# A change to a kernel

A Trainium2 kernel in raw Bass. Each change is traced through the code before it is run; then its result is given, and at the end why.

## The inputs

From the reference program:

~~~python
D_MODEL = 1024
BATCH = 1
SEQ = 1024
DEPTH = 1
CHUNK = 64
D_MIX = D_MODEL
D_CONV = D_MIX // 2
CONV_GROUPS = 8
CONV_WIDTH = 31
HEAD_DIM = 64
N_HEADS = (D_MIX - D_CONV) // HEAD_DIM
N_KV = 2
GROUP = N_HEADS // N_KV
WINDOW = 128
WINDOW_CHUNKS = WINDOW // CHUNK
IN_COLS = 2 * D_CONV + N_HEADS * HEAD_DIM + 2 * N_KV * HEAD_DIM
N_EXPERTS = 32
TOP_K = 4
D_FF = D_MODEL
SWIGLU_LIMIT = 7.0
SWIGLU_ALPHA = 1.702
EXPERT_BLOCK = 128
EPS = 1e-5
kernel_name = "hybrid_conformer_swa_sink_moe_block"
_drawn_inputs = setup_inputs
def setup_inputs(seed: int = 0) -> dict:
    key = jax.random.key(seed)
    ks = jax.random.split(key, 20)
    f32 = jnp.float32
    nrm = lambda k, shape, s: jax.random.normal(k, shape, f32) * s
    return {
        "x": nrm(ks[0], (BATCH, SEQ, D_MODEL), 1.0),
        "norm1_g": 1.0 + nrm(ks[1], (D_MODEL,), 0.02),
        "w_in": nrm(ks[2], (D_MODEL, IN_COLS), D_MODEL ** -0.5),
        "conv_w": nrm(ks[3], (CONV_WIDTH, D_CONV), CONV_WIDTH ** -0.5),
        "conv_b": nrm(ks[4], (D_CONV,), 0.02),
        "conv_ln_g": 1.0 + nrm(ks[5], (D_CONV,), 0.02),
        "conv_ln_b": nrm(ks[6], (D_CONV,), 0.02),
        "q_norm_g": 1.0 + nrm(ks[7], (HEAD_DIM,), 0.02),
        "k_norm_g": 1.0 + nrm(ks[8], (HEAD_DIM,), 0.02),
        "sinks": nrm(ks[9], (N_HEADS,), 1.0),
        "w_out": nrm(ks[10], (D_MIX, D_MODEL), D_MIX ** -0.5),
        "norm2_g": 1.0 + nrm(ks[11], (D_MODEL,), 0.02),
        "router_w": nrm(ks[12], (D_MODEL, N_EXPERTS), D_MODEL ** -0.5),
        "router_b": nrm(ks[13], (N_EXPERTS,), 0.01),
        "w1": nrm(ks[14], (N_EXPERTS, D_MODEL, 2 * D_FF), D_MODEL ** -0.5),
        "b1": nrm(ks[15], (N_EXPERTS, 2 * D_FF), 0.02),
        "w2": nrm(ks[16], (N_EXPERTS, D_FF, D_MODEL), D_FF ** -0.5),
        "b2": nrm(ks[17], (N_EXPERTS, D_MODEL), 0.02),
    }
def setup_inputs(seed=0):
    import zlib
    import numpy as np
    out = dict(_drawn_inputs(seed))
    spreads = {}
    factors = {'q_norm_g': 6.055, 'k_norm_g': 3.577, 'sinks': 4.121, 'b1': 5.498, 'b2': 6.289}
    for name, (base, spread) in spreads.items():
        noise = np.random.default_rng([zlib.crc32(name.encode()), seed]).standard_normal(out[name].shape)
        drawn = base * np.exp(spread * noise) if base else spread * noise
        out[name] = __import__('jax').numpy.asarray(drawn.astype(out[name].dtype))
    for name, factor in factors.items():
        out[name] = (out[name] * factor).astype(out[name].dtype)
    return out
~~~

## The kernel

This version passes the check below. Parts that the changes do not touch are left out, as marked.

~~~python
from contextlib import ExitStack
import numpy as np
import concourse.bass as bass
from concourse import mybir
P = 128
SEQ, D = 1024, 1024
NT = SEQ // P
KD = D // P
D_CONV, WIDTH = 512, 31
CT = D_CONV // P
PAD = WIDTH - 1
HD, NH, NKV = 64, 8, 2
GROUP = NH // NKV
QKV = NH * HD + 2 * NKV * HD
CHUNK = 64
WIN = 3 * CHUNK
# ... lines 17 to 23 stand in the diff
NEG = -1.0e30
HALF = 512
def hybrid_block(nc, x, norm1_g, w_in, conv_w, conv_b, conv_ln_g, conv_ln_b, q_norm_g, k_norm_g, sinks,
# ... lines 27 to 32 left out
    rows_d = nc.dram_tensor("token_rows", [SEQ, ROW], f32, kind="Internal").ap()
    with ExitStack() as ctx:
        ctx.enter_context(nc.allow_non_contiguous_dma(reason="small constants"))
        def sb(name, shape, dt=f32):
            return ctx.enter_context(nc.sbuf_tensor(name, shape, dt))
        def sem(name):
            return ctx.enter_context(nc.semaphore(name))
        KW = 256
        arena = sb("arena", [P, 184 * KW + 192])
# ... lines 42 to 61 left out
        zeros = part(140, D)[0:2, :]
# ... lines 63 to 67 left out
        S = part(9.5, NH, WIN)
# ... lines 69 to 80 left out
        vrow = part(112, 2, ROW)
        zT = part(128, CT, PAD + SEQ)
# ... lines 83 to 96 left out
        b2_sb = part(140, D)[0:NE, :]
        rln = part(96, 2, HALF)
        ident = sb("ident", [P, P])
# ... lines 100 to 108 left out
        cols = sb("cols", [P, 32 + CT * WIDTH])
        b1T = sb("b1T", [P, NE * 2 * MT])
# ... lines 111 to 117 stand in the diff
        nmx = sb("nmx", [P, NH])
        sd = sb("sd", [P, NH])
# ... lines 120 to 130 left out
        GT = sb("GT", [NE, P])
        Mb = sb("Mb", [P, NT, NE], bf16)
        Mf = sb("Mf", [P, NT, NE])
# ... lines 134 to 145 left out
        idf = sb("idf", [P, 4])
        idx_next = sb("idx_next", [P, 2], i32)
# ... lines 148 to 152 left out
            return cols[:, c:c + 1]
        bank = [ctx.enter_context(nc.psum_tensor(f"bank{b}", [P, HALF], f32)) for b in range(8)]
# ... lines 155 to 161 stand in the diff
        glu_mm, glu_ev, z_ready = sem("glu_mm"), sem("glu_ev"), sem("z_ready")
        q_mm, kv_mm, q_ev, kv_ev = sem("q_mm"), sem("kv_mm"), sem("q_ev"), sem("kv_ev")
        hss, hrs, qn_ready = sem("hss"), sem("hrs"), sem("qn_ready")
        qt_mm, qt_ev, s_mm, s_ev = sem("qt_mm"), sem("qt_ev"), sem("s_mm"), sem("s_ev")
        m_ready, e_ready, p_ready = sem("m_ready"), sem("e_ready"), sem("p_ready")
        pt_mm, pt_ev, o_mm, o_ev = sem("pt_mm"), sem("pt_ev"), sem("o_mm"), sem("o_ev")
        conv_done, mean_mm, cen_done, csq_done, var_mm = (sem(n) for n in (
            "conv_done", "mean_mm", "cen_done", "csq_done", "var_mm"))
# ... lines 170 to 177 stand in the diff
        rank_mm, diag_ready, tab_mm, tab_ready = (sem(n) for n in ("rank_mm", "diag_ready", "tab_mm", "tab_ready"))
        w1_in = [sem(f"w1_in{c}") for c in range(4)]
        w2_in = [sem(f"w2_in{c}") for c in range(2)]
        oh_ready, idx_mm, idx_ready, gath_in = sem("oh_ready"), sem("idx_mm"), sem("idx_ready"), sem("gath_in")
        xt_mm, xt_ev, cur_ready = sem("xt_mm"), sem("xt_ev"), sem("cur_ready")
        hid_mm, hid_free, g1_ready, sg_ready, sg_free, act_ready = (sem(n) for n in (
            "hid_mm", "hid_free", "g1_ready", "sg_ready", "sg_free", "act_ready"))
        y_mm, yT_ev, yt_mm, yt_ev = sem("y_mm"), sem("yT_ev"), sem("yt_mm"), sem("yt_ev")
        added = [sem(f"added{i}") for i in range(2)]
        pool_past = sem("pool_past")
        dve_own, act_own, pool_own, dve_loop = sem("dve_own"), sem("act_own"), sem("pool_own"), sem("dve_loop")
# ... lines 189 to 191 left out
        def store_rows(sp, t):
            sp.wait_ge(gate_ready, t + 1)
            sp.dma_start(rows_d[t * P:(t + 1) * P, :], vrow[:, t % 2, :]).then_inc(row_out[t % 2], 16)
            sp.wait_ge(h2_ready, t + 1)
            sp.dma_start(out2[t * P:(t + 1) * P, :], hb[:, t % 4, :]).then_inc(h_out[t % 4], 16)
        def expert(w, e):
            return w[e] if isinstance(e, int) else w[ds(e, 1), :, :].rearrange("e a b -> (e a) b")
        def load_w1(sp, c, e):
            src = expert(w1, e)
            for side in range(2):
                lo = side * FF + c * 256
                sp.dma_start(w1_sb[:, :, lo:lo + 256],
                             src[:, lo:lo + 256].rearrange("(k p) n -> p k n", p=P)).then_inc(w1_in[c], 16)
        def load_w2(sp, c, e):
            src = expert(w2, e)
            sp.dma_start(w2_sb[:, :, c * HALF:(c + 1) * HALF],
                         src[:, c * HALF:(c + 1) * HALF].rearrange("(k p) n -> p k n", p=P)).then_inc(w2_in[c], 16)
        @block.sync
        def _(sp):
# ... lines 211 to 216 left out
            sp.dma_start(w_qkv, w_in[:, 2 * D_CONV:].rearrange("(k p) n -> p k n", p=P)).then_inc(wqkv_in, 16)
            sp.wait_ge(glu_mm, 2 * CT)
            sp.dma_start(w_o[:, 0:CT, :], w_out[0:D_CONV, :].rearrange("(k p) n -> p k n", p=P)).then_inc(wo_in, 16)
# ... lines 220 to 225 left out
            sp.wait_ge(z_ready, 2 * CT)
# ... lines 227 to 229 left out
            sp.dma_start(b2_sb, b2).then_inc(b2_in, 16)
# ... lines 231 to 243 left out
            with sp.Fori(1, n_pass) as q:
# ... lines 245 to 248 left out
                for c in range(2):
                    sp.wait_ge(y_mm, q * KD + (4 * c + 4 - KD))
                    load_w2(sp, c, e)
        def gather(pool, n):
            pool.wait_ge(idx_ready, n)
            pool.sem_inc(pool_past, 1)
            for h in range(2):
                pool.indirect_dma_start(out=gath[:, h, :], out_offset=None, in_=rows_d,
                                        in_offset=bass.IndirectOffsetOnAxis(ap=idx_next[:, h:h + 1], axis=0)
                                        ).then_inc(gath_in, 16)
        def add_rows(pool, h, n, rows=None):
            pool.indirect_dma_start(out=out2, out_offset=bass.IndirectOffsetOnAxis(ap=idx_cur[0:n, h:h + 1], axis=0),
                                    in_=ytok[0:n, h, :] if rows is None else rows, in_offset=None, compute_op=ALU.add).then_inc(added[h], 16)
        @block.gpsimd
        def _(pool):
            own = [0]
            def link(ins):
# ... lines 266 to 281 stand in the diff
            for lo, base, step in ((0, 2 * CHUNK - 1, -1), (CHUNK, -CHUNK, 1)):
                link(pool.affine_select(out=mask_rest[lo:lo + CHUNK, :], in_=mask_rest[lo:lo + CHUNK, :],
# ... lines 284 to 287 left out
            for dst, pattern, cm in ((iota_s[:], [[1, SLOTS]], 0), (iota_e[:], [[1, NE]], 0),
                                     (tokcode[:, :, 0], [[1, NT]], 0), (tokcode[:, :, 1], [[0, NT]], 1),
                                     (tokid[:], [[P, NT]], 1), (qcol[:], [[0, 1]], 1)):
# ... lines 291 to 303 stand in the diff
                pool.tensor_tensor(zT[:, c, PAD + h * HALF:PAD + (h + 1) * HALF], sigb[:, i % 2, :],
                                   valb[:, i % 2, :], ALU.mult).then_inc(z_ready, 1)
            for i in range(2 * CT):
                glu(i)
            for s in range(NT):
                pool.wait_ge(hss, s + 1)
# ... lines 310 to 327 stand in the diff
                tier = pool.value_load(tabI[0:1, ds(q + 64, 1)])
                pool.wait_ge(cur_ready, q + 1)
                pool.wait_ge(xt_mm, q * 4 + 4)
                gather(pool, q + 2)
# ... lines 332 to 334 left out
                pool.sem_inc(pool_past, 1)
                for i, n in enumerate(TIERS):
# ... lines 337 to 375 left out
        def _(a):
            own = [0]
            def link(ins):
                own[0] += 1
                ins.then_inc(act_own, 1)
                a.wait_ge(act_own, own[0])
# ... lines 382 to 394 left out
            for dst, src in small:
                a.dma_start(dst, src).then_inc(small_in, 16)
            for t in range(NT):
                a.wait_ge(x_in[t], 16)
                if t >= 1:
                    a.wait_ge(xss, t)
                a.activation(sqx, xin[:, t, :], ACT.Square, accum_out=ss[:, 0, t:t + 1]).then_inc(xss, 1)
            a.wait_ge(cols_done, 1)
            for g in range(0, 2 * KD, 2):
                h, k = divmod(g, KD)
                a.wait_ge(ut_mm, g + 1)
                a.activation(uT[:, k, h * HALF:(h + 1) * HALF], bank[6][:], ACT.Copy, scale=col(G1 + k)
                             ).then_inc(ut_act, 1)
            for i in range(2 * CT):
                a.wait_ge(glu_mm, i + 1)
                if i >= 2:
                    a.wait_ge(z_ready, i - 1)
                a.activation(sigb[:, i % 2, :], bank[2 * (i % 2) + 1][:], ACT.Sigmoid).then_inc(glu_ev, 1)
# ... lines 413 to 424 stand in the diff
            def take_qT(s):
                a.wait_ge(qt_mm, s + 1)
# ... lines 427 to 440 left out
                a.activation(PTp, bank[2][:].rearrange("p (j q) -> p j q", j=NH), ACT.Copy).then_inc(pt_ev, 1)
            def take_o(s):
# ... lines 443 to 458 stand in the diff
            take_PT(NT - 1)
            take_o(NT - 1)
            for i in range(2 * CT):
                h, c = divmod(i, CT)
# ... lines 463 to 468 stand in the diff
                if i >= 2:
                    a.wait_ge(mix_ready, i - 1)
                src = cT[:, c, h * HALF:(h + 1) * HALF]
                a.activation(sigl[:, i % 2, :], src, ACT.Sigmoid, bias=col(LB + c), scale=col(LG + c))
                a.activation(src, src, ACT.Identity, bias=col(LB + c), scale=col(LG + c)).then_inc(sil_act, 1)
            def h_square(t):
                a.wait_ge(h_ready, t + 1)
                if t >= 1:
                    a.wait_ge(h_sq, t)
                a.activation(hsq, hb[:, t % 4, :], ACT.Square, accum_out=ss[:, 2, t:t + 1]
                             ).then_inc(h_sq, 1)
            def take_vT(t):
                if t >= 1:
                    a.wait_ge(lg_mm, t)
                for b in range(2):
                    a.wait_ge(vt_mm, 2 * t + b + 1)
                    a.activation(vT[:, 4 * b:4 * b + 4, :], bank[4 + b][:].rearrange("p (k q) -> p k q", k=4),
                                 ACT.Copy).then_inc(vt_ev, 1)
            def gate_exp(t):
                a.wait_ge(lg_neg, t + 1)
                a.activation(eg[:], lg[:], ACT.Exp, bias=gs[:, 0:1]).then_inc(eg_ready, 1)
# ... lines 490 to 504 stand in the diff
            with a.Fori(0, n_pass) as q:
                tier = a.value_load(tabI[0:1, ds(q + 64, 1)])
                for i, n in enumerate(TIERS):
# ... lines 508 to 510 left out
        def dve_pass(v, q, n, e, e_next, prep, one_hots, take_idx, take_xT):
            q8 = v.snap(q * 8)
            q32 = v.snap(q * OWN)
            own = [0]
            def link(ins):
                own[0] += 1
                ins.then_inc(dve_loop, 1)
                v.wait_ge(dve_loop, q32 + own[0])
            link(v.tensor_copy(b1c[:], b1T[:, ds(e * (2 * MT), 2 * MT)]))
            def hidden_a(m):
# ... lines 521 to 526 left out
                v.tensor_scalar(l1[:, r, 0:n], bank[r][:, SLOTS:SLOTS + n], b1c[:, MT + m:MT + m + 1], LIMIT + 1.0,
                                ALU.add, ALU.min).then_inc(hid_free, 1)
            def hidden_b(m):
# ... lines 530 to 532 left out
                v.tensor_tensor(tt[:, r, 0:n], g1[:, r, 0:n], sg[:, r, 0:n], ALU.mult).then_inc(dve_loop, 1)
                v.wait_ge(dve_loop, q32 + own[0])
                v.sem_inc(sg_free, 1)
# ... lines 536 to 538 left out
            for m in range(1, MT):
# ... lines 540 to 544 left out
                if m == 3:
# ... lines 546 to 550 left out
                    v.sem_inc(cur_ready, 1)
                if m == 4:
                    v.wait_ge(idx_mm, q + 2)
                    first, second = take_idx()
                    link(first)
                    second().then_inc(idx_ready, 1)
            hidden_b(MT - 1)
            q4 = v.snap(q * 4 + 4)
            for i in range(4):
                take_xT(q4, i)
            v.sem_inc(dve_loop, OWN - own[0])
        @block.vector
        def _(v):
            own = [0]
            def link(ins):
                own[0] += 1
                ins.then_inc(dve_own, 1)
                v.wait_ge(dve_own, own[0])
            for t in range(NT):
                v.wait_ge(xrs, t + 1)
                v.tensor_scalar(xin[:, t, :], xin[:, t, :], rs[:, 0, t:t + 1], None, ALU.mult).then_inc(u_ready, 1)
                if t == 0:
                    v.wait_ge(cols_mm, 1)
                    v.tensor_copy(cols[:, 0:30], bank[4][:, 0:30])
                    v.tensor_copy(cols[:, CW:CW + CT * WIDTH], bank[4][:, CW:CW + CT * WIDTH])
# ... lines 576 to 578 left out
                    for k in range(KD):
                        last = v.tensor_scalar(rw[:, k, :], rw[:, k, :], col(G2 + k), None, ALU.mult)
                    last.then_inc(cols_done, 1)
            for g in range(1, 2 * KD, 2):
                h, k = divmod(g, KD)
# ... lines 584 to 591 stand in the diff
                                         ALU.mult, ALU.add))
                else:
                    link(v.scalar_tensor_tensor(cT[:, c, :], zT[:, c, j:j + SEQ], col(CW + c * WIDTH + j),
                                                cT[:, c, :], ALU.mult, ALU.add))
            def some_taps(n):
                for c, j in taps[:n]:
# ... lines 598 to 604 stand in the diff
                v.wait_ge(hrs, s + 1)
                if s >= 1:
                    v.wait_ge(qt_mm, s)
                r = rs[:, 1, 0:10]
                v.tensor_tensor(qn[:, 0:GROUP], qs[:, 0:HALF].rearrange("p (g j d) -> p j g d", g=NKV, j=GROUP),
                                r[:, 0:NH].rearrange("p (g j) -> p j g", g=NKV).unsqueeze(3)
                                .to_broadcast([P, GROUP, NKV, HD]), ALU.mult)
                v.tensor_tensor(qn[:, GROUP], qs[:, HALF:HALF + P].rearrange("p (g d) -> p g d", g=NKV),
                                r[:, NH:10].unsqueeze(2).to_broadcast([P, NKV, HD]), ALU.mult).then_inc(qn_ready, 1)
            def softmax_a(s):
                m = (mask_first if s == 0 else mask_rest).unsqueeze(1).to_broadcast([P, 2, WIN])
                if s >= 1:
                    v.wait_ge(p_ready, s)
                for b in range(4):
                    v.wait_ge(s_mm, 4 * s + b + 1)
                    ins = v.scalar_tensor_tensor(S[:, 2 * b:2 * b + 2, :],
                                                 bank[b][:, 0:2 * WIN].rearrange("p (h w) -> p h w", h=2),
                                                 HD ** -0.5, m, ALU.mult, ALU.add)
                    ins.then_inc(s_ev, 1)
                v.wait_ge(s_ev, 4 * s + 4)
                link(v.tensor_reduce(mx[:], S, AX.X, ALU.max))
                link(v.tensor_tensor(mx[:], mx[:], sink[:], ALU.max))
                v.tensor_scalar_mul(nmx[:], mx[:], -1.0)
                v.tensor_tensor(sd[:], sink[:], mx[:], ALU.subtract).then_inc(m_ready, 1)
            def softmax_b(s):
                v.wait_ge(e_ready, s + 1)
                link(v.tensor_tensor(den[:], den[:], es[:], ALU.add))
                link(v.reciprocal(rden[:], den[:]))
                if s >= 1:
                    v.wait_ge(pt_mm, 3 * s)
                v.tensor_tensor(prob[:, :, CHUNK:], S, rden[:].unsqueeze(2).to_broadcast([P, NH, WIN]), ALU.mult
                                ).then_inc(p_ready, 1)
# ... lines 637 to 649 stand in the diff
                v.wait_ge(mean_mm, h + 1)
                t_ = cT[:, c, h * HALF:(h + 1) * HALF]
                v.tensor_tensor(t_, t_, bank[6 + h][:], ALU.subtract).then_inc(cen_done, 1)
            for h in range(2):
                v.wait_ge(var_mm, h + 1)
# ... lines 655 to 661 stand in the diff
                h, c = divmod(i, CT)
                v.wait_ge(sil_act, i + 1)
                t_ = cT[:, c, h * HALF:(h + 1) * HALF]
                v.tensor_tensor(t_, t_, sigl[:, i % 2, :], ALU.mult).then_inc(mix_ready, 1)
            def residual(t):
                v.wait_ge(xh_in[t % 2], 16 * (t // 2 + 1))
                if t >= 4:
                    v.wait_ge(h_out[t % 4], 16 * (t // 4))
                for b in range(2):
                    v.wait_ge(wo_mm, 2 * t + b + 1)
                    last = v.tensor_tensor(hb[:, t % 4, b * HALF:(b + 1) * HALF], bank[2 * (t % 2) + b][:],
                                           xh[:, t % 2, b * HALF:(b + 1) * HALF], ALU.add)
                last.then_inc(h_ready, 1)
            def norm_v(t):
                v.wait_ge(h_rs, t + 1)
                if t >= 2:
                    v.wait_ge(row_out[t % 2], 16 * (t // 2))
                v.tensor_scalar(vrow[:, t % 2, 0:D], hb[:, t % 4, :], rs[:, 2, t:t + 1], None, ALU.mult
                                ).then_inc(v_ready, 1)
            def route(t):
                v.wait_ge(lg_mm, t + 1)
                link(v.tensor_tensor(lg[:], bank[6][:, 0:NE], rb[:], ALU.add))
                link(v.max(top8[:], lg[:]))
                v.tensor_scalar_mul(gs[:, 0:1], top8[:, 0:1], -1.0).then_inc(lg_neg, 1)
                link(v.max_index(ix8[:], top8[:], lg[:]))
                link(v.tensor_copy(ixf[:], ix8[:]))
                link(v.tensor_scalar(mk[:, 0, :], iota_e[:], ixf[:, 0:1], None, ALU.is_equal))
                for k in range(1, TOPK):
# ... lines 690 to 696 stand in the diff
                link(v.reciprocal(gs[:, 2:3], gs[:, 1:2]))
                v.tensor_scalar(vrow[:, t % 2, D:ROW], gg[:], gs[:, 2:3], None, ALU.mult).then_inc(gate_ready, 1)
            def add_b2(t):
                v.wait_ge(b2_mm, t + 1)
                for b in range(2):
# ... lines 702 to 714 stand in the diff
            v.tensor_copy(pos[:].rearrange("p t e -> p (t e)"), bank[0][:, 0:NT * NE])
            link(v.tensor_copy(nE[:], bank[0][:, NT * NE:NT * NE + NE]))
            link(v.tensor_tensor(rka[:], tokid[:].unsqueeze(2).to_broadcast([P, NT, NE]), pos[:], ALU.subtract))
            link(v.tensor_tensor(rka[:], rka[:], nE[:].unsqueeze(1).to_broadcast([P, NT, NE]), ALU.add))
            link(v.tensor_tensor(rkd[:], pos[:], rka[:], ALU.subtract))
            link(v.tensor_tensor(rkd[:], rkd[:], Mf[:], ALU.mult))
            link(v.tensor_tensor(rank[:], rka[:], rkd[:], ALU.add))
            def prep(ranks, base):
                return v.tensor_scalar(r8[:], ranks, base, None, ALU.subtract)
            def one_hots():
                for t in range(NT):
                    last = v.tensor_scalar(onehot[:, t, :], iota_s[:], r8[:, t:t + 1], None, ALU.is_equal)
# ... lines 727 to 732 stand in the diff
            link(v.scalar_tensor_tensor(cum[:, 0, 16:], nE[:], 3.0 * SLOTS, tb[:, 1, :], ALU.is_gt, ALU.add))
            for i in range(5):
                k = 1 << i
                link(v.tensor_tensor(cum[:, (i + 1) % 2, 16:], cum[:, i % 2, 16:], cum[:, i % 2, 16 - k:16 + NE - k],
                                     ALU.add))
            last_pass = cum[:, 1, 16:]
            link(v.tensor_scalar(tb[:, 0, :], last_pass, qcol[:], None, ALU.is_le))
            link(v.tensor_tensor(tb[:, 1, :], tb[:, 0, :], last_pass, ALU.mult))
            v.tensor_reduce(tc[:, 0:1], tb[:, 0, :], AX.X, ALU.add)
# ... lines 742 to 748 left out
            link(v.tensor_scalar(tc[:, 5:6], tc[:, 4:5], float(TIERS[0]), None, ALU.is_gt))
            for i in range(1, len(TIERS) - 1):
                link(v.scalar_tensor_tensor(tc[:, 5 + i:6 + i], tc[:, 4:5], float(TIERS[i]), tc[:, 4 + i:5 + i],
                                            ALU.is_gt, ALU.add))
            tier_col = 5 + len(TIERS) - 2
            link(v.tensor_scalar_min(tc[:, 0:1], tc[:, 0:1], float(NE - 1)))
            for i, c in enumerate((0, tier_col, 3)):
                last = v.tensor_scalar(diag[:, i, :], ident[:, 0:64], tc[:, c:c + 1], None, ALU.mult)
            last.then_inc(diag_ready, 1)
            v.wait_ge(tab_mm, 1)
# ... lines 759 to 783 stand in the diff
                tier = v.value_load(tabI[0:1, ds(q + 64, 1)])
                e = v.value_load(tabI[0:1, ds(q, 1)])
                e_next = v.value_load(tabI[0:1, ds(q + 1, 1)])
                for i, n in enumerate(TIERS):
                    with v.If(tier == i):
                        dve_pass(v, q, n, e, e_next, prep, one_hots, take_idx, take_xT)
        def pe_pass(pe, q, n, slots_to_tokens, trans_x):
            mm = pe.matmul
            q2, q4, q8 = pe.snap(q * 2), pe.snap(q * 4 + 4), pe.snap(q * 8)
            q16, q32 = pe.snap(q * 16 + 16), pe.snap(q * 32 + 32)
            pe.wait_ge(xt_ev, q4)
# ... lines 795 to 835 left out
            pe.wait_ge(idx_ready, q + 2)
            trans_x(q4, 0)
# ... lines 838 to 842 left out
            trans_x(q4, 1)
# ... lines 844 to 846 left out
            trans_y(3)
# ... lines 848 to 862 stand in the diff
                pe.transpose(bank[4][:, CW + c * WIDTH:CW + (c + 1) * WIDTH], rows_cw[0:WIDTH, c * P:(c + 1) * P],
                             ident[0:WIDTH, 0:WIDTH])
            for g in range(4):
                last = pe.transpose(bank[5][:, g * P:(g + 1) * P], rows_b1[:, g, :], ident[:])
            last.then_inc(cols_mm, 1)
            for g in range(2 * KD):
                h, k = divmod(g, KD)
# ... lines 870 to 878 left out
            for i in range(2 * CT):
                c, h = divmod(i, 2)
                if i < 2:
                    pe.wait_ge(ut_act, KD // 2 * (h + 1))
                    pe.wait_ge(ut_dve, KD // 2 * (h + 1))
                if i >= 2:
                    pe.wait_ge(glu_ev, 2 * (i - 1))
                for side in range(2):
                    for k in range(KD):
                        lo = side * D_CONV + c * P
# ... lines 889 to 906 stand in the diff
                              stop=k == KD - 1)
                last.then_inc(kv_mm, 1)
            def trans_q(s):
                pe.wait_ge(qn_ready, s + 1)
# ... lines 911 to 913 left out
                for j in range(GROUP):
                    pe.transpose(bank[6][:, j * P:(j + 1) * P], flat[:, j, :], ident[:])
                pe.transpose(bank[7][:, 0:P], flat[:, GROUP, :], ident[:]).then_inc(qt_mm, 1)
            def scores(s):
                pe.wait_ge(qt_ev, s + 1)
                if s == 0:
                    pe.wait_ge(glu_ev, 4 * CT)
# ... lines 921 to 930 left out
            def trans_p(s):
# ... lines 932 to 936 left out
                for h in range(NH):
                    last = pe.transpose(bank[2][:, h * CHUNK:(h + 1) * CHUNK], prob[0:CHUNK, h, 0:P],
                                        ident[0:CHUNK, 0:CHUNK])
                last.then_inc(pt_mm, 1)
            def weigh_v(s):
                pe.wait_ge(pt_ev, 3 * s + 3)
                for g in range(NKV):
                    o = bank[3][g * HD:(g + 1) * HD, :]
                    last = mm(o, vv[:, s, g * HD:(g + 1) * HD], PTc[:, g * GROUP:(g + 1) * GROUP, :],
                              start=True, stop=s == 0)
                    if s >= 1:
                        last = mm(o.rearrange("p (j q) -> p j q", j=GROUP)[:, :, 0:CHUNK],
# ... lines 949 to 964 stand in the diff
            trans_p(NT - 1)
            weigh_v(NT - 1)
            def out_half(t, part_):
                if part_ == 0:
                    if t == 0:
                        pe.wait_ge(wo_in, 48)
                        pe.wait_ge(pt_ev, 3 * NT)
                        pe.wait_ge(o_ev, NT)
                    if t >= 2:
                        pe.wait_ge(h_ready, t - 1)
                for b in range(2):
                    for i in range(CT):
                        src = (aT if part_ == 0 else cT)[:, i, t * P:(t + 1) * P]
                        k = i + (CT if part_ == 0 else 0)
                        last = mm(bank[2 * (t % 2) + b][:], src, w_o[:, k, b * HALF:(b + 1) * HALF],
                                  start=part_ == 0 and i == 0, stop=part_ == 1 and i == CT - 1)
                    if part_ == 1:
                        last.then_inc(wo_mm, 1)
            def channel_sum(src, ready, done):
                for h in range(2):
                    ready(h)
                    for c in range(CT):
# ... lines 987 to 1011 stand in the diff
                        for k in range(4):
                            c = 4 * b + k
# ... lines 1014 to 1019 stand in the diff
                    else:
                        pe.wait_ge(lg_neg, u)
                    for k in range(KD):
# ... lines 1023 to 1041 stand in the diff
                    own_tile = u == t
                    last = mm(bank[0][:, t * NE:(t + 1) * NE], tri_b[:] if own_tile else ones_b[:], Mb[:, u, :],
                              start=u == 0, stop=u == min(t, NT - 1))
            last.then_inc(rank_mm, 1)
            def slots_to_tokens(n):
                pe.wait_ge(oh_ready, n)
                for h in range(2):
                    for t in range(NT):
                        last = mm(bank[6][:, 2 * h:2 * h + 2], onehot[:, t, h * P:(h + 1) * P], tokcode[:, t, :],
                                  start=t == 0, stop=t == NT - 1)
                last.then_inc(idx_mm, 1)
            def trans_x(before, i):
                if i >= 1:
                    pe.wait_ge(xt_ev, before + i)
                for k in (2 * i, 2 * i + 1):
                    for h in range(2):
# ... lines 1058 to 1063 stand in the diff
               ).then_inc(tab_mm, 1)
            pe.wait_ge(gath_in, 32)
            for i in range(4):
                trans_x(0, i)
            pe.wait_ge(h2_ready, NT)
            pe.wait_ge(tab_ready, 1)
            n_pass = pe.value_load(tabI[0:1, 128:129], min_val=NE, max_val=QMAX)
            with pe.Fori(0, n_pass) as q:
                tier = pe.value_load(tabI[0:1, ds(q + 64, 1)])
                for i, n in enumerate(TIERS):
# ... lines 1074 to 1090 left out
~~~

## The check

Each version is built for the chip and then run in the instruction-level simulator with its race detector on. The run must end, and the outputs must be finite and agree with the reference within bounds. A version can fail by a data race, a semaphore race, a deadlock, NaN or inf, wrong values, a read of memory that it has not written, or a refusal by the build. The simulator fills memory that was never written with NaN and refuses most reads of bytes that still belong to an earlier tile.

## Change 1, to the kernel above

~~~diff
--- before.py
+++ after.py
@@ -17,7 +17,7 @@
 NE, TOPK, FF = 32, 4, 1024
 MT = FF // P
 SLOTS = 256
-TIERS = [96, 128, 160, 192, 256]
+TIERS = [80, 96, 112, 120, 128, 136, 144, 152, 160, 176, 192, 256]
 QMAX = NE + SEQ * TOPK // SLOTS
 ROW = D + NE
 LIMIT, ALPHA, EPS = 7.0, 1.702, 1e-5
@@ -111,7 +111,7 @@
         rw = sb("rw", [P, KD, NE])
         sink = sb("sink", [P, NH])
         rb = sb("rb", [P, NE])
-        mhalf = sb("mhalf", [P, HALF])
+        mhalf = sb("mhalf", [P, 16])
         ss = sb("ss", [P, 3, 16])
         rs = sb("rs", [P, 3, 16])
         mx = sb("mx", [P, NH])
@@ -155,7 +155,7 @@
         x_in = [sem(f"x_in{t}") for t in range(NT)]
         wcv_in, wqkv_in, wo_in, small_in = sem("wcv_in"), sem("wqkv_in"), sem("wo_in"), sem("small_in")
         xh_in = [sem(f"xh_in{i}") for i in range(2)]
-        b2_in, consts = sem("b2_in"), sem("consts")
+        b2_in, ident_ready, consts = sem("b2_in"), sem("ident_ready"), sem("consts")
         cols_mm, cols_done = sem("cols_mm"), sem("cols_done")
         xsq, xss, xrs, u_ready = sem("xsq"), sem("xss"), sem("xrs"), sem("u_ready")
         ut_mm, ut_act, ut_dve = sem("ut_mm"), sem("ut_act"), sem("ut_dve")
@@ -170,8 +170,8 @@
         lvar, lrs, cn_done, sil_act, mix_ready = (sem(n) for n in (
             "lvar", "lrs", "cn_done", "sil_act", "mix_ready"))
         wo_mm, h_ready, h_sq, h_rs, v_ready = (sem(n) for n in ("wo_mm", "h_ready", "h_sq", "h_rs", "v_ready"))
-        vt_mm, vt_ev, lg_mm, lg_neg, eg_ready, gate_ready = (sem(n) for n in (
-            "vt_mm", "vt_ev", "lg_mm", "lg_neg", "eg_ready", "gate_ready"))
+        vt_mm, vt_ev, lg_mm, lg_neg, eg_ready, gate_ready, mask_ready = (sem(n) for n in (
+            "vt_mm", "vt_ev", "lg_mm", "lg_neg", "eg_ready", "gate_ready", "mask_ready"))
         gt_mm, gt_ev, b2_mm, h2_ready = sem("gt_mm"), sem("gt_ev"), sem("b2_mm"), sem("h2_ready")
         row_out = [sem(f"row_out{i}") for i in range(2)]
         h_out = [sem(f"h_out{i}") for i in range(4)]
@@ -266,16 +266,24 @@
                 own[0] += 1
                 ins.then_inc(pool_own, 1)
                 pool.wait_ge(pool_own, own[0])
+            def rsqrt_mean(dst, src, n, done):
+                w = src.shape[-1]
+                link(pool.tensor_scalar(src, src, 1.0 / n, EPS, ALU.mult, ALU.add))
+                pool.tensor_tensor(dst, src, mhalf[:, 0:w], ALU.pow).then_inc(done, 1)
             link(pool.memset(ident[:], 0.0))
             link(pool.affine_select(out=ident[:], in_=ident[:], compare_op=ALU.not_equal, fill=1.0, base=0,
                                     pattern=[[-1, P]], channel_multiplier=1))
+            pool.sem_inc(ident_ready, 1)
+            link(pool.memset(mhalf[:, 0:16], -0.5))
+            link(pool.memset(zT[:, :, 0:PAD], 0.0))
+            for t in range(NT):
+                pool.wait_ge(xss, t + 1)
+                rsqrt_mean(rs[:, 0, t:t + 1], ss[:, 0, t:t + 1], D, xrs)
             link(pool.memset(ones_f[:], 1.0))
             link(pool.memset(ones_ln[:], 1.0 / D_CONV))
             link(pool.memset(ones_b[:], 1.0))
             link(pool.affine_select(out=tri_b[:], in_=ones_b[:], compare_op=ALU.is_gt, fill=0.0, base=0,
                                     pattern=[[1, P]], channel_multiplier=-1))
-            link(pool.memset(mhalf[:], -0.5))
-            link(pool.memset(zT[:, :, 0:PAD], 0.0))
             link(pool.memset(kT[:, 0:CHUNK], 0.0))
             link(pool.memset(prob, 0.0))
             link(pool.memset(mask_rest, 0.0))
@@ -291,13 +299,6 @@
                 link(pool.iota(dst, pattern=pattern, base=0, channel_multiplier=cm,
                                allow_small_or_imprecise_dtypes=True))
             pool.sem_inc(consts, 1)
-            def rsqrt_mean(dst, src, n, done):
-                w = src.shape[-1]
-                link(pool.tensor_scalar(src, src, 1.0 / n, EPS, ALU.mult, ALU.add))
-                pool.tensor_tensor(dst, src, mhalf[:, 0:w], ALU.pow).then_inc(done, 1)
-            for t in range(NT):
-                pool.wait_ge(xss, t + 1)
-                rsqrt_mean(rs[:, 0, t:t + 1], ss[:, 0, t:t + 1], D, xrs)
             def glu(i):
                 pool.wait_ge(glu_ev, 2 * (i + 1))
                 c, h = divmod(i, 2)
@@ -310,18 +311,16 @@
                 if s >= 1:
                     pool.wait_ge(qn_ready, s)
                 rsqrt_mean(rs[:, 1, 0:10], ss[:, 1, 0:10], HD, hrs)
-            for h in range(2):
-                pool.wait_ge(lvar, h + 1)
-                pool.tensor_tensor(rln[:, h, :], rln[:, h, :], mhalf[:], ALU.pow).then_inc(lrs, 1)
             for t in range(NT):
                 pool.wait_ge(h_sq, t + 1)
                 rsqrt_mean(rs[:, 2, t:t + 1], ss[:, 2, t:t + 1], D, h_rs)
             for i in range(2):
                 pool.wait_ge(row_out[i], 16 * (NT // 2))
+            gather(pool, 1)
             for i in range(4):
                 pool.wait_ge(h_out[i], 16 * (NT // 4))
+            pool.wait_ge(b2_mm, NT)
             link(pool.memset(zeros, 0.0))
-            gather(pool, 1)
             pool.wait_ge(tab_ready, 1)
             n_pass = pool.value_load(tabI[0:1, 128:129], min_val=NE, max_val=QMAX)
             with pool.Fori(0, n_pass) as q:
@@ -413,12 +412,12 @@
                 a.activation(valb[:, i % 2, :], bank[2 * (i % 2)][:], ACT.Copy).then_inc(glu_ev, 1)
             def take_q(s):
                 a.wait_ge(q_mm, s + 1)
-                if s >= 1:
-                    a.wait_ge(qn_ready, s)
                 a.activation(qs[:, 0:HALF], bank[4][:], ACT.Copy)
                 a.activation(sq[:, 0:HALF], bank[4][:], ACT.Square).then_inc(q_ev, 1)
             def take_kv(s):
                 a.wait_ge(kv_mm, s + 1)
+                if s >= 1:
+                    a.wait_ge(qn_ready, s)
                 a.activation(qs[:, HALF:HALF + P], bank[5][:, 0:P], ACT.Copy)
                 a.activation(sq[:, HALF:HALF + P], bank[5][:, 0:P], ACT.Square)
                 a.activation(vv[:, s, :], bank[5][:, P:2 * P], ACT.Copy).then_inc(kv_ev, 1)
@@ -443,16 +442,16 @@
                 a.wait_ge(o_mm, s + 1)
                 a.activation(aT[:, :, s * P:(s + 1) * P], bank[3][:].rearrange("p (j q) -> p j q", j=GROUP), ACT.Copy
                              ).then_inc(o_ev, 1)
+            take_kv(0)
             take_q(0)
-            take_kv(0)
             for s in ATTN:
+                if s + 1 < NT:
+                    take_kv(s + 1)
                 take_qT(s)
-                if s + 1 < NT:
-                    take_q(s + 1)
                 if s >= 1:
                     take_PT(s - 1)
                 if s + 1 < NT:
-                    take_kv(s + 1)
+                    take_q(s + 1)
                 if s >= 1:
                     take_o(s - 1)
                 exps(s)
@@ -463,6 +462,9 @@
                 a.wait_ge(cen_done, i + 1)
                 a.activation(sqT[:, c, h * HALF:(h + 1) * HALF], cT[:, c, h * HALF:(h + 1) * HALF], ACT.Square
                              ).then_inc(csq_done, 1)
+            for h in range(2):
+                a.wait_ge(lvar, h + 1)
+                a.activation(rln[:, h, :], rln[:, h, :], ACT.Sqrt).then_inc(lrs, 1)
             for i in range(2 * CT):
                 h, c = divmod(i, CT)
                 a.wait_ge(cn_done, i + 1)
@@ -490,15 +492,16 @@
             def take_GT(t):
                 a.wait_ge(gt_mm, t + 1)
                 a.activation(GT[:], bank[7][0:NE, 0:P], ACT.Copy).then_inc(gt_ev, 1)
-            for t in range(NT + 2):
-                if t < NT:
-                    h_square(t)
+            for t in range(NT + 1):
                 if 1 <= t <= NT:
                     take_vT(t - 1)
                 if t >= 2:
                     take_GT(t - 2)
+                if t < NT:
+                    h_square(t)
                 if 1 <= t <= NT:
                     gate_exp(t - 1)
+            take_GT(NT - 1)
             a.sem_inc(yT_ev, 2)
             a.wait_ge(tab_ready, 1)
             n_pass = a.value_load(tabI[0:1, 128:129], min_val=NE, max_val=QMAX)
@@ -584,8 +587,13 @@
                 v.wait_ge(ut_mm, g + 1)
                 v.tensor_scalar(uT[:, k, h * HALF:(h + 1) * HALF], bank[7][:], col(G1 + k), None, ALU.mult
                                 ).then_inc(ut_dve, 1)
-            taps = [(c, j) for c in range(CT) for j in range(WIDTH)]
+            taps = [(c, j) for c in range(2) for j in range(WIDTH)]
+            taps += [(c, j) for j in range(WIDTH) for c in (2, 3)]
             def tap(c, j):
+                def link(ins):
+                    own[0] += 1
+                    ins.then_inc(dve_own, 1)
+                    v.wait_ge(dve_own, own[0] if c < 2 else own[0] - 1)
                 if j == 0:
                     v.wait_ge(z_ready, 2 * (c + 1))
                     link(v.tensor_scalar(cT[:, c, :], zT[:, c, 0:SEQ], col(CW + c * WIDTH), col(CB + c),
@@ -598,7 +606,7 @@
                     tap(c, j)
                 del taps[:n]
             def norm_qk(s):
-                v.wait_ge(kv_ev, s + 1)
+                v.wait_ge(q_ev, s + 1)
                 v.tensor_reduce(ss[:, 1, 0:10], sq.rearrange("p (h d) -> p h d", d=HD), AX.X, ALU.add
                                 ).then_inc(hss, 1)
                 some_taps(1)
@@ -637,13 +645,15 @@
             some_taps(2 * WIDTH)
             norm_qk(0)
             for s in ATTN:
+                some_taps(2)
                 if s + 1 < NT:
                     norm_qk(s + 1)
+                softmax_a(s)
+                some_taps(2)
+                softmax_b(s)
                 some_taps(3)
-                softmax_a(s)
-                some_taps(3)
-                softmax_b(s)
             some_taps(len(taps))
+            v.wait_ge(dve_own, own[0])
             v.sem_inc(conv_done, 1)
             for i in range(2 * CT):
                 h, c = divmod(i, CT)
@@ -655,7 +665,9 @@
                 v.tensor_scalar_add(rln[:, h, :], bank[6 + h][:], EPS).then_inc(lvar, 1)
             for i in range(2 * CT):
                 h, c = divmod(i, CT)
-                v.wait_ge(lrs, h + 1)
+                if c == 0:
+                    v.wait_ge(lrs, h + 1)
+                    link(v.reciprocal(rln[:, h, :], rln[:, h, :]))
                 t_ = cT[:, c, h * HALF:(h + 1) * HALF]
                 v.tensor_tensor(t_, t_, rln[:, h, :], ALU.mult).then_inc(cn_done, 1)
             for i in range(2 * CT):
@@ -690,7 +702,7 @@
                     dst = Mf[:, t, :] if k == TOPK - 1 else mk[:, k % 2, :]
                     link(v.scalar_tensor_tensor(dst, iota_e[:], ixf[:, k:k + 1], mk[:, (k - 1) % 2, :],
                                                 ALU.is_equal, ALU.add))
-                v.tensor_copy(Mb[:, t, :], Mf[:, t, :])
+                v.tensor_copy(Mb[:, t, :], Mf[:, t, :]).then_inc(mask_ready, 1)
                 v.wait_ge(eg_ready, t + 1)
                 link(v.tensor_tensor(gg[:], eg[:], Mf[:, t, :], ALU.mult))
                 link(v.tensor_reduce(gs[:, 1:2], gg[:], AX.X, ALU.add))
@@ -702,13 +714,12 @@
                     t_ = hb[:, t % 4, b * HALF:(b + 1) * HALF]
                     last = v.tensor_tensor(t_, t_, bank[4 + b][:], ALU.add)
                 last.then_inc(h2_ready, 1)
-            for t in range(NT + 2):
+            for t in range(NT + 1):
                 if t < NT:
                     residual(t)
+                    norm_v(t)
                 if 1 <= t <= NT:
                     route(t - 1)
-                if t < NT:
-                    norm_v(t)
                 if t >= 2:
                     add_b2(t - 2)
             v.wait_ge(rank_mm, 1)
@@ -727,6 +738,15 @@
                 last.then_inc(oh_ready, 1)
             link(prep(rank[:, :, 0], 0.0))
             one_hots()
+            add_b2(NT - 1)
+            def take_idx():
+                halves = idf[:].rearrange("p (h c) -> p c h", c=2)
+                return v.tensor_copy(idf[:], bank[6][:, 0:4]), lambda: v.scalar_tensor_tensor(
+                    idx_next[:], halves[:, 0], float(P), halves[:, 1], ALU.mult, ALU.add)
+            v.wait_ge(idx_mm, 1)
+            first, second = take_idx()
+            link(first)
+            second().then_inc(idx_ready, 1)
             link(v.memset(cum[:], 0.0))
             link(v.tensor_scalar(tb[:, 0, :], nE[:], float(SLOTS), 1.0, ALU.is_gt, ALU.add))
             link(v.scalar_tensor_tensor(tb[:, 1, :], nE[:], 2.0 * SLOTS, tb[:, 0, :], ALU.is_gt, ALU.add))
@@ -759,25 +779,18 @@
             v.tensor_copy(tabI[:, 0:128], bank[1][:, 0:128])
             v.tensor_copy(baseB[:], bank[1][:, 128:192])
             v.tensor_copy(tabI[:, 128:129], last_pass[:, NE - 1:NE]).then_inc(tab_ready, 1)
-            def take_idx():
-                link_ins = v.tensor_copy(idf[:], bank[6][:, 0:4])
-                return link_ins, lambda: v.scalar_tensor_tensor(
-                    idx_next[:], idf[:].rearrange("p (h c) -> p c h", c=2)[:, 0], float(P),
-                    idf[:].rearrange("p (h c) -> p c h", c=2)[:, 1], ALU.mult, ALU.add)
             def take_xT(before, i):
                 v.wait_ge(xt_mm, before + i + 1)
                 for k in (2 * i, 2 * i + 1):
                     last = v.tensor_scalar(xT[:, k, :], bank[6][:, (k % 2) * SLOTS:(k % 2 + 1) * SLOTS],
                                            col(G2 + k), None, ALU.mult)
                 last.then_inc(xt_ev, 1)
-            v.wait_ge(idx_mm, 1)
-            first, second = take_idx()
-            link(first)
-            second().then_inc(idx_ready, 1)
             for i in range(4):
                 take_xT(0, i)
             v.sem_inc(hid_free, 2)
             v.sem_inc(sg_free, 2)
+            for i in range(4):
+                v.wait_ge(h_out[i], 16 * (NT // 4))
             v.wait_ge(tab_ready, 1)
             n_pass = v.value_load(tabI[0:1, 128:129], min_val=NE, max_val=QMAX)
             with v.Fori(0, n_pass) as q:
@@ -848,15 +861,15 @@
             trans_x(q4, 2)
             down(6, range(MT))
             trans_y(4)
+            trans_x(q4, 3)
             down(7, range(MT))
             trans_y(5)
-            trans_x(q4, 3)
             trans_y(6)
             trans_y(7)
         @block.tensor
         def _(pe):
             mm = pe.matmul
-            pe.wait_ge(consts, 1)
+            pe.wait_ge(ident_ready, 1)
             pe.wait_ge(small_in, 16 * N_SMALL)
             pe.transpose(bank[4][:, 0:30], rows30[0:30, :], ident[0:30, 0:30])
             for c in range(CT):
@@ -889,18 +902,22 @@
                         last = mm(bank[2 * (i % 2) + side][:], w_cv[:, k, lo:lo + P], uT[:, k, h * HALF:(h + 1) * HALF],
                                   start=k == 0, stop=k == KD - 1)
                 last.then_inc(glu_mm, 1)
-            def proj_q(s):
+            def proj_q(s, ks=range(KD)):
                 if s == 0:
                     pe.wait_ge(wqkv_in, 16)
                     pe.wait_ge(cols_done, 1)
                 else:
                     pe.wait_ge(q_ev, s)
-                for k in range(KD):
+                for k in ks:
                     last = mm(bank[4][:], uT[:, k, s * P:(s + 1) * P], w_qkv[:, k, 0:HALF], start=k == 0,
                               stop=k == KD - 1)
-                last.then_inc(q_mm, 1)
+                if KD - 1 in ks:
+                    last.then_inc(q_mm, 1)
             def proj_kv(s):
-                if s >= 1:
+                if s == 0:
+                    pe.wait_ge(wqkv_in, 16)
+                    pe.wait_ge(cols_done, 1)
+                else:
                     pe.wait_ge(kv_ev, s)
                 for k in range(KD):
                     last = mm(bank[5][:, 0:2 * P], uT[:, k, s * P:(s + 1) * P], w_qkv[:, k, HALF:QKV], start=k == 0,
@@ -949,16 +966,18 @@
                                   vv[:, s - 1, g * HD:(g + 1) * HD], PTp[:, g * GROUP:(g + 1) * GROUP, :],
                                   start=False, stop=True)
                 last.then_inc(o_mm, 1)
+            proj_kv(0)
             proj_q(0)
-            proj_kv(0)
             for s in ATTN:
+                if s + 1 < NT:
+                    proj_kv(s + 1)
                 trans_q(s)
                 if s + 1 < NT:
-                    proj_q(s + 1)
+                    proj_q(s + 1, range(KD - 2))
                 if s >= 1:
                     trans_p(s - 1)
                 if s + 1 < NT:
-                    proj_kv(s + 1)
+                    proj_q(s + 1, [KD - 2, KD - 1])
                 if s >= 1:
                     weigh_v(s - 1)
                 scores(s)
@@ -987,25 +1006,37 @@
                         last = mm(bank[6 + h][:], ones_ln[:], src[:, c, h * HALF:(h + 1) * HALF], start=c == 0,
                                   stop=c == CT - 1)
                     last.then_inc(done, 1)
+            pe.wait_ge(consts, 1)
             pe.wait_ge(conv_done, 1)
             channel_sum(cT, lambda h: pe.wait_ge(qt_ev, NT), mean_mm)
             out_half(0, 0)
             channel_sum(sqT, lambda h: pe.wait_ge(csq_done, CT * (h + 1)), var_mm)
             out_half(1, 0)
-            for t in range(NT + 2):
+            def trans_gates(u):
+                pe.wait_ge(gate_ready, u + 1)
+                pe.wait_ge(lvar, 2)
+                pe.transpose(bank[7][0:NE, 0:P], vrow[:, u % 2, D:ROW], ident[:]).then_inc(gt_mm, 1)
+            def gates_b2(u):
+                if u == 0:
+                    pe.wait_ge(b2_in, 16)
+                else:
+                    pe.wait_ge(h2_ready, u)
+                pe.wait_ge(vt_ev, 2 * min(u + 2, NT))
+                pe.wait_ge(gt_ev, u + 1)
+                for b in range(2):
+                    last = mm(bank[4 + b][:], GT[:], b2_sb[:, b * HALF:(b + 1) * HALF], start=True, stop=True)
+                last.then_inc(b2_mm, 1)
+            for t in range(NT + 1):
                 if t < NT:
                     if t >= 2:
                         out_half(t, 0)
-                    if t == 0:
-                        pe.wait_ge(mix_ready, 2 * CT)
-                    out_half(t, 1)
                 if 1 <= t <= NT:
                     u = t - 1
                     pe.wait_ge(v_ready, u + 1)
                     if u >= 2:
                         pe.wait_ge(h2_ready, u - 1)
                     if u == 0:
-                        pe.wait_ge(kv_ev, NT)
+                        pe.wait_ge(q_ev, NT)
                     for b in range(2):
                         if u >= 1:
                             pe.wait_ge(vt_ev, 2 * u)
@@ -1014,6 +1045,16 @@
                             last = pe.transpose(bank[4 + b][:, k * P:(k + 1) * P],
                                                 vrow[:, u % 2, c * P:(c + 1) * P], ident[:])
                         last.then_inc(vt_mm, 1)
+                if t < NT:
+                    if t == 0:
+                        pe.wait_ge(mix_ready, CT)
+                    if t == NT // 2:
+                        pe.wait_ge(mix_ready, 2 * CT)
+                    out_half(t, 1)
+                if t >= 2:
+                    trans_gates(t - 2)
+                if 1 <= t <= NT:
+                    u = t - 1
                     pe.wait_ge(vt_ev, 2 * u + 2)
                     if u == 0:
                         pe.wait_ge(lvar, 2)
@@ -1023,19 +1064,8 @@
                         last = mm(bank[6][:, 0:NE], vT[:, k, :], rw[:, k, :], start=k == 0, stop=k == KD - 1)
                     last.then_inc(lg_mm, 1)
                 if t >= 2:
-                    u = t - 2
-                    if u == 0:
-                        pe.wait_ge(b2_in, 16)
-                    else:
-                        pe.wait_ge(h2_ready, u)
-                    pe.wait_ge(gate_ready, u + 1)
-                    pe.wait_ge(vt_ev, 2 * min(u + 2, NT))
-                    pe.transpose(bank[7][0:NE, 0:P], vrow[:, u % 2, D:ROW], ident[:]).then_inc(gt_mm, 1)
-                    pe.wait_ge(gt_ev, u + 1)
-                    for b in range(2):
-                        last = mm(bank[4 + b][:], GT[:], b2_sb[:, b * HALF:(b + 1) * HALF], start=True, stop=True)
-                    last.then_inc(b2_mm, 1)
-            pe.wait_ge(gate_ready, NT)
+                    gates_b2(t - 2)
+            pe.wait_ge(mask_ready, NT)
             pe.wait_ge(h_ready, NT)
             for t in range(NT + 1):
                 for u in range(min(t, NT - 1) + 1):
@@ -1058,6 +1088,8 @@
                         last = pe.transpose(bank[6][:, (k % 2) * SLOTS + h * P:(k % 2) * SLOTS + (h + 1) * P],
                                             gath[:, h, k * P:(k + 1) * P], ident[:])
                 last.then_inc(xt_mm, 1)
+            trans_gates(NT - 1)
+            gates_b2(NT - 1)
             slots_to_tokens(1)
             pe.wait_ge(diag_ready, 1)
             mm(bank[1][:, 0:192], ones_f[:], diag[:].rearrange("p a b -> p (a b)"), start=True, stop=True
~~~

### Trace

1. The hunks in order:
- `TIERS` goes from 5 to 12 entries: arms of every `If`, `tc` columns, row counts.
- `mhalf` shrinks to 16 columns.
- New semaphores `ident_ready` and `mask_ready`.
- Pool: `rsqrt_mean` and the `xrs` loop move ahead of most constants; the `rln` power is removed; `gather(pool, 1)` moves before the `h_out` waits; a `b2_mm` wait is added.
- ACT: kv before q; Sqrt on `rln`; new order in the tile loop.
- DVE: taps of c=2,3 interleaved, with a wait one count short; `norm_qk` waits `q_ev`; reciprocal on `rln`; `norm_v` before `route`; `add_b2(NT-1)` and `take_idx` moved; `h_out` waits added.
- PE: `trans_x(q4, 3)` earlier; starts on `ident_ready`; `proj_q` split; gate transpose and b2 product split; `mix_ready` in two parts; rank waits `mask_ready`.

2. `mhalf`: the remaining reader is `mhalf[:, 0:w]` with w of 1 or 10. The 512-wide reader, `rln`, is gone. `memset(mhalf[:, 0:16], -0.5)` is linked before the first `rsqrt_mean`. Closed.

3. PE now starts without `consts`. Which Pool constants does it read before `pe.wait_ge(consts, 1)`? Transposes read `ident`, covered by `ident_ready`, raised after a linked wait. `scores` reads `kT[:, 0:CHUNK]` and `trans_p` reads `prob`, both Pool memsets. Their linked completions precede Pool's `hrs` increments; DVE waits `hrs` before `qn_ready`; PE waits `qn_ready`. The masks reach `softmax_a` by the same route. `ones_ln`, `ones_b` and `tri_b` are used after the new `consts` wait.
`consts` now needs `xss` up to 8, which ACT produces from `x_in` alone on the printed lines. The zT pad is cleared before the `z_ready` increments. Closed.

4. Taps. With c>=2, tap k is issued, then `dve_own` must reach k-1. Sequence (2,0), (3,0), (2,1): before (2,1) is issued, the wait after (3,0) has guaranteed (2,0). The same holds through (3,30). VectorE is strict FIFO, so the Trainium skill's VectorE queue rule makes count k-1 mean that tap k-1 finished. Taps of c=0,1 wait fully: `some_taps(2 * WIDTH)` takes exactly those 62. The inner `link` mutates the outer `own` list, so the softmax links stay in count. Of the other 62, up to 8+8*7=64 slots are offered; slicing an emptied list is harmless. `v.wait_ge(dve_own, own[0])` precedes `conv_done`. Closed.

5. Attention order, s=0. PE: proj_kv(0), proj_q(0), proj_kv(1), trans_q(0), proj_q(1) k 0..5, proj_q(1) k 6,7, scores(0). ACT: take_kv(0), take_q(0), take_kv(1), take_qT(0), take_q(1), exps(0). take_kv(1) waits `qn_ready` 1, from DVE `norm_qk(0)`, which waits `q_ev` 1. No cycle.
For s=4: DVE norm_qk(5) needs `q_ev` 6, hence take_PT(3), hence trans_p(3), hence `p_ready` 4 from softmax_b(3), an earlier DVE iteration. weigh_v(3) follows proj_q(5) on PE; take_o(3) follows take_q(5) on ACT. Consistent. At s=7 the `s + 1 < NT` guards drop the projections.
The bank 4 accumulation is open across trans_p, which writes bank 2; the tail has start false. A first_mm clears only its own bank, as the Trainium skill's PSUM page says. proj_kv(0) waits `cols_done`, so bank 5's early transposes are read.
Overwrite of `qs`: take_kv(s) waits `qn_ready` s, and take_q(s) follows it on strict FIFO ACT. `norm_qk` on `q_ev` covers both parts for the same reason, and so does `pe.wait_ge(q_ev, NT)` for banks 4 and 5. Closed.

6. Does a hidden load use kv as the end of `w_qkv`'s life? Lines 220-225, 227-229 and 231-243 of SP are left out and unchanged. A gate there on `kv_mm` or `kv_ev` would now be early. The printed lines do not show one; this stays open without evidence.

7. `rln`: DVE adds EPS (`lvar`), ACT takes Sqrt in place (`lrs`), DVE takes the reciprocal once per h at c==0 with a link, then multiplies. That is 1/sqrt(var+eps) again, with finite positive input. ACT reaches the Sqrt after its csq loop and before the `cn_done` loop; DVE raises `cn_done` only after `lrs`. No cycle. Pool drops both its `lvar` waits and its work there together. Closed.

8. `mix_ready`: i=0..3 are h=0, tokens 0..511, tiles 0..3; the wait of CT=4 at t=0 covers them, and 8 at t=4 covers tiles 4..7. Closed.

9. Tile loop, t=3.
- PE: out_half(3,0), vT(2) on `v_ready` 3 and `h2_ready` 1, out_half(3,1), gate transpose 1 on `gate_ready` 2, logits 2 on `vt_ev` 6, gates_b2(1) on `vt_ev` 6, `gt_ev` 2 and `h2_ready` 1.
- ACT: take_vT(2), take_GT(1), h_square(3), gate_exp(2).
- DVE: residual(3), norm_v(3), route(2), add_b2(1).
residual(3) needs `wo_mm` 8, which PE gives before its later waits; norm_v(3) needs `h_rs` 4 from h_square(3), which precedes gate_exp(2). route(2) supplies `lg_neg` 3. No cycle.
Banks 4,5: vT(3) waits `h2_ready` 2, after add_b2(1) read them. At u=1 no wait is needed, since gates_b2(0) follows vT(1).
`vrow`: norm_v(3) overwrites tile 1 after `row_out[1]` 16; PE read tile 1's first D columns before `lg_mm` 2, awaited in route(1). Gate columns of tile 1 are overwritten by route(3), which waits `lg_mm` 4, later on PE than gate transpose 1. Closed.

10. Tail. PE: rank (`mask_ready` 8, `h_ready` 8), trans_gates(7), gates_b2(7), slots_to_tokens(1), table product, `gath_in` 32. DVE: rank reads, one_hots, add_b2(7), `idx_mm` 1, `idx_ready` 1, tables, take_xT. ACT: take_GT(7) after its loop. Pool: `row_out`, gather on `idx_ready` 1, then `h_out`.
SP's row store 7 needs `gate_ready` 8 and the earlier `h2_ready` 7, both met by the end of t=8. No cycle. Mb's copy carries `mask_ready` itself. Bank 6 is free because trans_gates(7) waited `gate_ready` 8. `zeros` and `b2_sb` share slot 140, and `b2_mm` NT plus `h_out` order that memset. Closed.

11. Gather before `h_out`: can `gath`, or `xT` from take_xT, lie on `hb` still being stored? The addresses are left out. The DRAM side holds: the gather reads `rows_d` after `row_out`, and accumulation into `out2` still follows `h_out`. DVE's added `h_out` waits cover its writes in the loop. The placement of `gath` and `xT` remains unseen.

12. `TIERS`: columns run from 5 to `tier_col` = 5+12-2 = 15, so `tc` needs 16 columns; its shape is left out. Non-member tokens rank after members, so any n not below the count has distinct rows with zero gates. n-128 gives 8, 16, 24 and so on; partition starts remain 0. More arms repeat `snap` calls (five in each PE arm), and whether that presses on registers cannot be told.

13. `trans_x(q4, 3)` before down(7): it waits `xt_ev` q4+3 from take_xT(2), which DVE runs after hidden_b and which does not need down(7). It writes bank 6 only. Closed.

14. No printed line fails. The riskiest new access is the gather running ahead of `h_out`; `rows_d` is closed by the `row_out` waits, and DVE's loop writes by its new `h_out` waits. The open points are unseen addresses, the size of `tc`, SP's hidden gates and registers. The forecast is a pass.

Verdict before the run: it passes the check (chance of passing: 77 in 100).

### Result

The version passed the check.

## Why change 1 passed

A near version failed with a data race:

~~~text
RaceCondition: Single-core race (core 0)
WRITE(arena) without proper synchronization with prior op READ(arena) which is PE instruction #930, but this WRITE is only synchronized with PE instructions through #884.
Prior Instruction I-6736 :  PE Matmult wait:S[gt_ev]>=8 out=[dt.float32@bank4_set:[[512, 128], [1, 512]]] in=[dt.float32@arena_set+35840:[[47296, 32], [1, 512]], dt.float32@GT_set:[[128, 32], [1, 128]]] start_tensor_calc=True stop_tensor_calc=True tile_size=(32, 128) tile_position=(0, 0) 
Current Instruction I-396 :  PL Memset wait:S[row_out1]>=64 out=[dt.float32@arena_set+35840:[[47296, 2], [1, 1024]]] mode=Const constant=0  update:S[pool_own]++1
~~~

From that version to this one:

~~~diff
--- before.py
+++ after.py
@@ -317,8 +317,9 @@
             for i in range(2):
                 pool.wait_ge(row_out[i], 16 * (NT // 2))
-            link(pool.memset(zeros, 0.0))
             gather(pool, 1)
             for i in range(4):
                 pool.wait_ge(h_out[i], 16 * (NT // 4))
+            pool.wait_ge(b2_mm, NT)
+            link(pool.memset(zeros, 0.0))
             pool.wait_ge(tab_ready, 1)
             n_pass = pool.value_load(tabI[0:1, 128:129], min_val=NE, max_val=QMAX)
@@ -789,4 +790,6 @@
             v.sem_inc(hid_free, 2)
             v.sem_inc(sg_free, 2)
+            for i in range(4):
+                v.wait_ge(h_out[i], 16 * (NT // 4))
             v.wait_ge(tab_ready, 1)
             n_pass = v.value_load(tabI[0:1, 128:129], min_val=NE, max_val=QMAX)
~~~

`zeros` is `part(140, D)[0:2, :]` and `b2_sb` is `part(140, D)[0:NE, :]`, so the memset overwrites two rows of the `b2` table. The change delays the last use of that table: `gates_b2(NT - 1)` now runs after the rank products. `pool.wait_ge(b2_mm, NT)`, placed before `link(pool.memset(zeros, 0.0))`, holds the write until that product is complete.

The near version put the memset straight after the `row_out` waits. Row store 7 needs only `gate_ready` 8 and, in queue order, `h2_ready` 7, so `row_out1` can reach 64 while the last b2 product is pending. Its message names that pair: memset I-396, `wait:S[row_out1]>=64`, against matmul I-6736, `wait:S[gt_ev]>=8`. Both are at arena offset 35840, which is 140 × 256. The memset was ordered with PE only through #884; the read is #930.

Code and message decide it: where another engine overwrites shared bytes with no barrier in between, a wait must cover their last reader. In the passing kernel before the change, the `h_out` waits stood before the memset. `h_out[3]` at 32 implies `h2_ready` 8, which follows `b2_mm` 8. The new version has those waits in front again, plus the direct one. Whether either alone suffices is not run.

On a chip. No chip run of this version is shown, and a pass in the simulator leaves that open.

The trace in hindsight. Step 10 decided it: "`zeros` and `b2_sb` share slot 140, and `b2_mm` NT plus `h_out` order that memset" is the pair of the near version's message. Step 14 ranked the gather ahead of `h_out` as riskier; the message shows the memset as the access that failed.

The pass settles, for the simulator, the open doubts of steps 6, 11 and 12: SP's hidden gates, the placement of `gath` and `xT`, the width of `tc` (16 columns needed) and the registers. Those steps said they rested on left-out lines. Step 5 also leaned on unprinted text: the order in `ATTN`, the copy out of bank 5, and the first part of `trans_p`.

To carry over. When a change delays the last reader of a buffer that shares its arena slot with another, check that the overwriting instruction waits on that reader's own semaphore or one that follows it; here `row_out` did not follow the last b2 product.
